# A change to a kernel

A Trainium2 kernel in Tile. Each change is traced through the code before it is run; then its result is given, and at the end why.

## The reference

~~~python
import numpy as np
def setup_inputs():
    batch, dim_i, dim_j, dim_k = 32, 256, 256, 128
    return {
        "x": np.random.randn(batch, dim_i).astype(np.float32),
        "y": np.random.randn(batch, dim_j).astype(np.float32),
        "weight": np.random.randn(dim_k, dim_i, dim_j).astype(np.float32),
    }
def reference(x: np.ndarray, y: np.ndarray, weight: np.ndarray) -> np.ndarray:
    return np.einsum('bi,bj,kij->bk', x, y, weight).astype(np.float32)
import numpy as _np_drawn
_drawn = setup_inputs
def setup_inputs():
    _np_drawn.random.seed(89404950)
    return _drawn()
~~~

## The kernel

This version passes the check below.

~~~python
from contextlib import ExitStack
import concourse.bass as bass
import concourse.tile as tile
from concourse import bass_utils, mybir
from concourse._compat import with_exitstack
UNITS = (
    tuple(range(0, 32, 4)),
    tuple(range(1, 32, 4)),
    (2, 10, 18, 26, 6, 22),
    (3, 11, 19, 27),
    (14, 30, 7),
    (15, 31),
    (23,),
)
LOADS = (
    (16,), (8, 24), (4, 12, 20, 28), tuple(range(1, 32, 4)), (2, 10, 18, 26),
    (6, 22), (3, 11, 19, 27), (14, 30), (7,), (15, 31),
)
LAST = ((0, 4), (4, 6), (6, 7), (7, 8))
BANKS = 8
@with_exitstack
def kernel_body(
    ctx: ExitStack,
    tc: tile.TileContext,
    x: bass.AP,
    y: bass.AP,
    weight: bass.AP,
    out: bass.AP,
):
    nc = tc.nc
    P = 128
    f32 = mybir.dt.float32
    bf16 = mybir.dt.bfloat16
    mult = mybir.AluOpType.mult
    add = mybir.AluOpType.add
    AX = mybir.AxisListType.X
    B, I = x.shape
    _, J = y.shape
    K, _, _ = weight.shape
    KK = P // B
    IP = P // KK
    IC = I // IP
    G = K // KK
    Q = P // 32
    assert KK * B == P and IP * KK == P and IC * IP == I and G * KK == K
    places = [g for unit in UNITS for g in unit]
    place_of = {g: i for i, g in enumerate(places)}
    assert sorted(places) == list(range(G)) and len(UNITS[-1]) == 1 and B == 32
    def sbuf(name, shape, dtype):
        return nc.alloc_sbuf_tensor(name, shape, dtype).ap()
    def rows_of(groups):
        step = G // len(groups)
        assert all(g == groups[0] + n * step for n, g in enumerate(groups))
        v = weight.rearrange("(u s) (ip ic) j -> s ip u (ic j)", s=step, ic=IC)
        return v[groups[0]]
    def w_of(groups):
        at = [place_of[g] for g in groups]
        step = at[1] - at[0] if len(at) > 1 else 1
        assert all(a == at[0] + n * step for n, a in enumerate(at))
        return w_sb[:, at[0]:at[-1] + 1:step, :]
    w_sb = sbuf("w_sb", [P, G, IC * J], bf16)
    w0 = sbuf("w0", [P, IC * J], f32)
    x_sb = sbuf("x_sb", [B, I], f32)
    y_sb = sbuf("y_sb", [B, J], f32)
    ident = sbuf("ident", [P, P], f32)
    mask = sbuf("mask", [P, KK], f32)
    yt = sbuf("yt", [B, J // 32, B], f32)
    y_rep = sbuf("y_rep", [B, J // 32, B, KK], f32)
    x_rep = sbuf("x_rep", [B, IC, IP, KK], f32)
    xt = sbuf("xt", [P, IC, B], f32)
    xblk = sbuf("xblk", [P, IC, B, KK], bf16)
    y4 = sbuf("y4", [P, J], f32)
    tmp = sbuf("tmp", [P, 2, max(map(len, UNITS)), J], f32)
    acc = sbuf("acc", [P, G], f32)
    ps = nc.alloc_psum_tensor("ps", [P, BANKS, 2, J], f32).ap()
    s_w = [nc.alloc_semaphore(f"w{load[0]}") for load in LOADS]
    sem_of = {g: s for s, load in zip(s_w, LOADS) for g in load}
    s_last = [nc.alloc_semaphore(f"wl{lo}") for lo, _ in LAST]
    s_w0 = nc.alloc_semaphore("w0f")
    s_x = nc.alloc_semaphore("x")
    s_y = nc.alloc_semaphore("y")
    s_pool = nc.alloc_semaphore("pool")
    s_act = nc.alloc_semaphore("act")
    s_pe = nc.alloc_semaphore("pe")
    s_dve = nc.alloc_semaphore("dve")
    s_fin = nc.alloc_semaphore("fin")
    s_out = nc.alloc_semaphore("out")
    sems = [*s_w, *s_last, s_w0, s_x, s_y, s_pool, s_act, s_pe, s_dve, s_fin]
    nums = [s.num for s in sems]
    assert nums == list(range(nums[0], nums[0] + len(nums)))
    for ins in (
        nc.sync.dma_start(out=w0, in_=rows_of((0,))).then_inc(s_w0, 16),
        nc.scalar.dma_start(out=x_sb, in_=x).then_inc(s_x, 16),
        nc.scalar.dma_start(out=y_sb, in_=y).then_inc(s_y, 16),
    ):
        tc.no_tile_sem_insts.add(ins.ins.name)
    tc.close()
    tc.compile()
    pool, act, v, pe, sp = nc.gpsimd, nc.scalar, nc.vector, nc.tensor, nc.sync
    for n, (load, s) in enumerate(zip(LOADS, s_w)):
        pool.dma_start(out=w_of(load), in_=rows_of(load)).then_inc(s, 16)
        if n == 1:
            pool.memset(ident, 0.0).then_inc(s_pool, 1)
            pool.affine_select(
                out=ident, in_=ident, compare_op=mybir.AluOpType.not_equal, fill=1.0,
                base=0, pattern=[[-1, P]], channel_multiplier=1,
            )._wait_ge(s_pool, 1).then_inc(s_pool, 1)
    for s, (lo, hi) in zip(s_last, LAST):
        pool.dma_start(
            out=w_sb[:, G - 1, lo * J:hi * J],
            in_=rows_of(UNITS[-1])[:, :, lo * J:hi * J],
        ).then_inc(s, 16)
    for h in range(2):
        lo, hi = h * IC * J // 2, (h + 1) * IC * J // 2
        c = act.copy(out=w_sb[:, place_of[0], lo:hi], in_=w0[:, lo:hi])
        if h == 0:
            c._wait_ge(s_w0, 16)
        c.then_inc(s_act, 1)
    n_dve = 0
    def done(ins):
        nonlocal n_dve
        n_dve += 1
        ins.then_inc(s_dve, 1)
        return n_dve
    t = done(v.tensor_copy(
        out=x_rep,
        in_=x_sb.rearrange("b (ip ic) -> b ic ip", ic=IC).unsqueeze(3)
        .to_broadcast([B, IC, IP, KK]),
    )._wait_ge(s_x, 16))
    for q in range(Q):
        c = v.transpose(
            out=xt[q * 32:(q + 1) * 32, :, :],
            in_=x_rep[:, :, q * IP // Q:(q + 1) * IP // Q, :],
        )
        if q == 0:
            c._wait_ge(s_dve, t)
        done(c)
    t = done(v.tensor_reduce(
        out=mask, in_=ident.rearrange("p (ip kk) -> p kk ip", kk=KK), axis=AX, op=add,
    )._wait_ge(s_pool, 2))
    for kk in range(KK):
        c = v.tensor_scalar(
            out=xblk[:, :, :, kk], in0=xt, scalar1=mask[:, kk:kk + 1],
            scalar2=None, op0=mult,
        )
        if kk == 0:
            c._wait_ge(s_dve, t)
        t_x = done(c)
    t = done(v.transpose(
        out=yt, in_=y_sb.rearrange("b (jb j) -> b jb j", j=32),
    )._wait_ge(s_y, 16))
    t = done(v.tensor_copy(
        out=y_rep, in_=yt.unsqueeze(3).to_broadcast([B, J // 32, B, KK]),
    )._wait_ge(s_dve, t))
    BQ = B // Q
    for q in range(Q):
        c = v.transpose(
            out=y4[q * 32:(q + 1) * 32, :].rearrange("p (jb j) -> p jb j", j=32),
            in_=y_rep[:, :, q * BQ:(q + 1) * BQ, :],
        )
        if q == 0:
            c._wait_ge(s_dve, t)
        t = done(c)
    v.wait_ge(s_dve, t)
    def product(out, lhsT, rhs, first, last, load):
        return pe.add_instruction(mybir.InstMatmult(
            name=nc.get_next_instruction_name(), engine=mybir.EngineType.PE,
            ins=[pe.lower_ap(rhs), pe.lower_ap(lhsT)], outs=[pe.lower_ap(out)],
            start_tensor_calc=first, stop_tensor_calc=last,
            tile_size=(P, P), tile_position=(0, 0), ldweights=load,
        ))
    pe.wait_ge(s_act, 2)
    pe.wait_ge(s_dve, t_x)
    at_dve = t_x
    n_pe = 0
    freed = [0] * BANKS
    landed = set()
    p0 = bank = 0
    held = None
    for u, unit in enumerate(UNITS):
        n_g = len(unit)
        n_b = (n_g + 1) // 2
        if bank + n_b > BANKS:
            bank = 0
        free = max(freed[bank:bank + n_b])
        if free > at_dve:
            pe.wait_ge(s_dve, free)
            at_dve = free
        up = (len(UNITS) - 1 - u) % 2 == 0
        order = range(IC) if up else range(IC - 1, -1, -1)
        for n_ic, ic in enumerate(order):
            for h in range(n_b):
                n = min(2, n_g - 2 * h)
                at = p0 + 2 * h
                need = [sem_of[g] for g in places[at:at + n] if g in sem_of]
                need = [s for n_s, s in enumerate(need)
                        if s.num not in landed and s not in need[:n_s]]
                if u == len(UNITS) - 1:
                    need = [s for s, (lo, _) in zip(s_last, LAST) if lo == ic]
                landed |= {s.num for s in need}
                for s in need[:-1]:
                    pe.wait_ge(s, 16)
                c = product(
                    ps[:, bank + h, :n, :],
                    xblk[:, ic, :, :].rearrange("p b kk -> p (b kk)"),
                    w_sb[:, at:at + n, ic * J:(ic + 1) * J],
                    first=(n_ic == 0), last=(n_ic == IC - 1), load=(held != ic),
                )
                held = ic
                if need:
                    c._wait_ge(need[-1], 16)
                if n_ic == IC - 1 and h == n_b - 1:
                    c.then_inc(s_pe, 1)
        n_pe += 1
        prod = tmp[:, u % 2, :n_g, :]
        sums = ps[:, bank:bank + n_b, :, :].rearrange("p a h j -> p (a h) j")[:, :n_g, :]
        if n_g > 1:
            t = done(v.tensor_tensor(
                out=prod, in0=sums, in1=y4.unsqueeze(1).to_broadcast([P, n_g, J]), op=mult,
            )._wait_ge(s_pe, n_pe))
            freed[bank:bank + n_b] = [t] * n_b
            lo = 0
            while lo < n_g:
                hi = lo + 1
                while hi < n_g and unit[hi] - unit[hi - 1] == unit[lo + 1] - unit[lo]:
                    hi += 1
                step = unit[lo + 1] - unit[lo] if hi - lo > 1 else 1
                c = v.tensor_reduce(
                    out=acc[:, unit[lo]:unit[hi - 1] + 1:step], in_=prod[:, lo:hi, :],
                    axis=AX, op=add,
                )
                if lo == 0:
                    c._wait_ge(s_dve, t)
                done(c)
                lo = hi
        else:
            done(v.tensor_tensor_reduce(
                out=prod[:, 0, :], in0=sums[:, 0, :], in1=y4, scale=1.0, scalar=0.0,
                op0=mult, op1=add, accum_out=acc[:, unit[0]:unit[0] + 1],
            )._wait_ge(s_pe, n_pe))
        bank += n_b
        p0 += n_g
    out_v = out.rearrange("b (kk g) -> b kk g", kk=KK)
    sp.dma_start(out=out_v, in_=acc)._wait_ge(s_dve, n_dve).then_inc(s_out, 16)
    sp.sem_inc(s_fin, 1)
    pool.wait_ge(s_fin, 1)
    pool.dma_reset(range(nums[0], nums[-1] + 1))
    pool.sem_clear(range(nums[0], nums[-1] + 1))
    sp.wait_ge(s_out, 16)
    sp.sem_clear(s_out)
_INS = ['x', 'y', 'weight']
_OUTS = [((32, 128), 'float32')]
def kernel(**inputs):
    import numpy as _np
    import concourse.bacc as _bacc
    import concourse.tile as _tile
    from concourse import mybir as _mybir
    from concourse.bass_utils import run_bass_kernel_spmd as _run
    nc = _bacc.Bacc("TRN2", target_bir_lowering=False, num_devices=1)
    arrays, args = {}, []
    for name in _INS:
        a = _np.ascontiguousarray(inputs[name])
        if a.dtype.kind in "iu":
            a = a.astype(_np.int64)
        arrays[f"in_{name}_dram"] = a
        args.append(nc.dram_tensor(f"in_{name}_dram", a.shape, _mybir.dt.from_np(a.dtype), kind="ExternalInput").ap())
    for i, (shape, dtype) in enumerate(_OUTS):
        dt = _mybir.dt.from_np(_np.dtype(dtype))
        args.append(nc.dram_tensor(f"out_{i}_dram", shape, dt, kind="ExternalOutput").ap())
    with _tile.TileContext(nc) as tc:
        kernel_body(tc, *args)
    r = _run(nc, [arrays], core_ids=[0])
    got = tuple(r.results[0][f"out_{i}_dram"] for i in range(len(_OUTS)))
    return got[0]
~~~

## The check

Each version is built for the chip and then run in the instruction-level simulator with its race detector on. The run must end, and the outputs must be finite and agree with the reference within bounds. A version can fail by a data race, a semaphore race, a deadlock, NaN or inf, wrong values, a read of memory that it has not written, or a refusal by the build. The simulator fills memory that was never written with NaN and refuses most reads of bytes that still belong to an earlier tile. Tile gives a tile its slot at its first write; tiles of one tag take their slots in the order in which the code first writes them, while other ready work may be reordered; a deadlock over slots is found when the kernel is built.

## Change 1, to the kernel above

~~~diff
--- before.py
+++ after.py
@@ -4,19 +4,31 @@
 from concourse import bass_utils, mybir
 from concourse._compat import with_exitstack
 UNITS = (
-    tuple(range(0, 32, 4)),
+    tuple(range(0, 32, 4)) + (2, 10, 18, 26, 6, 22),
     tuple(range(1, 32, 4)),
-    (2, 10, 18, 26, 6, 22),
     (3, 11, 19, 27),
-    (14, 30, 7),
+    (7, 23),
+    (14, 30),
     (15, 31),
-    (23,),
 )
 LOADS = (
-    (16,), (8, 24), (4, 12, 20, 28), tuple(range(1, 32, 4)), (2, 10, 18, 26),
-    (6, 22), (3, 11, 19, 27), (14, 30), (7,), (15, 31),
+    ((16,), 0, 8),
+    ((8, 24), 0, 8),
+    ((4, 12, 20, 28), 0, 8),
+    ((2, 10, 18, 26), 0, 8),
+    ((6, 22), 0, 8),
+    (tuple(range(1, 32, 4)), 0, 8),
+    ((3, 11, 19, 27), 0, 8),
+    ((7, 23), 0, 8),
+    ((14, 30), 0, 4),
+    ((14, 30), 4, 8),
+    ((15, 31), 0, 3),
+    ((15, 31), 3, 5),
+    ((15, 31), 5, 6),
+    ((15,), 6, 8),
+    ((31,), 6, 7),
+    ((31,), 7, 8),
 )
-LAST = ((0, 4), (4, 6), (6, 7), (7, 8))
 BANKS = 8
 @with_exitstack
 def kernel_body(
@@ -45,7 +57,7 @@
     assert KK * B == P and IP * KK == P and IC * IP == I and G * KK == K
     places = [g for unit in UNITS for g in unit]
     place_of = {g: i for i, g in enumerate(places)}
-    assert sorted(places) == list(range(G)) and len(UNITS[-1]) == 1 and B == 32
+    assert sorted(places) == list(range(G)) and len(UNITS[-1]) == 2 and B == 32
     def sbuf(name, shape, dtype):
         return nc.alloc_sbuf_tensor(name, shape, dtype).ap()
     def rows_of(groups):
@@ -73,9 +85,11 @@
     tmp = sbuf("tmp", [P, 2, max(map(len, UNITS)), J], f32)
     acc = sbuf("acc", [P, G], f32)
     ps = nc.alloc_psum_tensor("ps", [P, BANKS, 2, J], f32).ap()
-    s_w = [nc.alloc_semaphore(f"w{load[0]}") for load in LOADS]
-    sem_of = {g: s for s, load in zip(s_w, LOADS) for g in load}
-    s_last = [nc.alloc_semaphore(f"wl{lo}") for lo, _ in LAST]
+    s_w = [nc.alloc_semaphore(f"w{n}") for n in range(len(LOADS))]
+    sem_of = {
+        (g, ic): s
+        for s, (groups, lo, hi) in zip(s_w, LOADS) for g in groups for ic in range(lo, hi)
+    }
     s_w0 = nc.alloc_semaphore("w0f")
     s_x = nc.alloc_semaphore("x")
     s_y = nc.alloc_semaphore("y")
@@ -85,7 +99,7 @@
     s_dve = nc.alloc_semaphore("dve")
     s_fin = nc.alloc_semaphore("fin")
     s_out = nc.alloc_semaphore("out")
-    sems = [*s_w, *s_last, s_w0, s_x, s_y, s_pool, s_act, s_pe, s_dve, s_fin]
+    sems = [*s_w, s_w0, s_x, s_y, s_pool, s_act, s_pe, s_dve, s_fin]
     nums = [s.num for s in sems]
     assert nums == list(range(nums[0], nums[0] + len(nums)))
     for ins in (
@@ -97,19 +111,17 @@
     tc.close()
     tc.compile()
     pool, act, v, pe, sp = nc.gpsimd, nc.scalar, nc.vector, nc.tensor, nc.sync
-    for n, (load, s) in enumerate(zip(LOADS, s_w)):
-        pool.dma_start(out=w_of(load), in_=rows_of(load)).then_inc(s, 16)
+    for n, ((groups, lo, hi), s) in enumerate(zip(LOADS, s_w)):
+        pool.dma_start(
+            out=w_of(groups)[:, :, lo * J:hi * J],
+            in_=rows_of(groups)[:, :, lo * J:hi * J],
+        ).then_inc(s, 16)
         if n == 1:
             pool.memset(ident, 0.0).then_inc(s_pool, 1)
             pool.affine_select(
                 out=ident, in_=ident, compare_op=mybir.AluOpType.not_equal, fill=1.0,
                 base=0, pattern=[[-1, P]], channel_multiplier=1,
             )._wait_ge(s_pool, 1).then_inc(s_pool, 1)
-    for s, (lo, hi) in zip(s_last, LAST):
-        pool.dma_start(
-            out=w_sb[:, G - 1, lo * J:hi * J],
-            in_=rows_of(UNITS[-1])[:, :, lo * J:hi * J],
-        ).then_inc(s, 16)
     for h in range(2):
         lo, hi = h * IC * J // 2, (h + 1) * IC * J // 2
         c = act.copy(out=w_sb[:, place_of[0], lo:hi], in_=w0[:, lo:hi])
@@ -188,33 +200,37 @@
             at_dve = free
         up = (len(UNITS) - 1 - u) % 2 == 0
         order = range(IC) if up else range(IC - 1, -1, -1)
-        for n_ic, ic in enumerate(order):
-            for h in range(n_b):
-                n = min(2, n_g - 2 * h)
-                at = p0 + 2 * h
-                need = [sem_of[g] for g in places[at:at + n] if g in sem_of]
-                need = [s for n_s, s in enumerate(need)
-                        if s.num not in landed and s not in need[:n_s]]
-                if u == len(UNITS) - 1:
-                    need = [s for s, (lo, _) in zip(s_last, LAST) if lo == ic]
-                landed |= {s.num for s in need}
-                for s in need[:-1]:
-                    pe.wait_ge(s, 16)
-                c = product(
-                    ps[:, bank + h, :n, :],
-                    xblk[:, ic, :, :].rearrange("p b kk -> p (b kk)"),
-                    w_sb[:, at:at + n, ic * J:(ic + 1) * J],
-                    first=(n_ic == 0), last=(n_ic == IC - 1), load=(held != ic),
-                )
-                held = ic
-                if need:
-                    c._wait_ge(need[-1], 16)
-                if n_ic == IC - 1 and h == n_b - 1:
-                    c.then_inc(s_pe, 1)
-        n_pe += 1
+        steps = [
+            (ic, h, 2 * h, min(2, n_g - 2 * h)) for ic in order for h in range(n_b)
+        ]
+        last = u == len(UNITS) - 1
+        if last:
+            steps = steps[:6] + [(6, 0, 0, 1), (7, 0, 0, 1), (6, 0, 1, 1), (7, 0, 1, 1)]
+        for n_step, (ic, h, o, n) in enumerate(steps):
+            need = []
+            for g in unit[o:o + n]:
+                s = sem_of.get((g, ic))
+                if s is not None and s.num not in landed:
+                    landed.add(s.num)
+                    need.append(s)
+            for s in need[:-1]:
+                pe.wait_ge(s, 16)
+            c = product(
+                ps[:, bank + h, o - 2 * h:o - 2 * h + n, :],
+                xblk[:, ic, :, :].rearrange("p b kk -> p (b kk)"),
+                w_sb[:, p0 + o:p0 + o + n, ic * J:(ic + 1) * J],
+                first=(n_step < n_b), last=(n_step >= len(steps) - n_b),
+                load=(held != ic),
+            )
+            held = ic
+            if need:
+                c._wait_ge(need[-1], 16)
+            if n_step == len(steps) - 1 or (last and n_step == len(steps) - 3):
+                n_pe += 1
+                c.then_inc(s_pe, 1)
         prod = tmp[:, u % 2, :n_g, :]
         sums = ps[:, bank:bank + n_b, :, :].rearrange("p a h j -> p (a h) j")[:, :n_g, :]
-        if n_g > 1:
+        if not last:
             t = done(v.tensor_tensor(
                 out=prod, in0=sums, in1=y4.unsqueeze(1).to_broadcast([P, n_g, J]), op=mult,
             )._wait_ge(s_pe, n_pe))
@@ -234,10 +250,11 @@
                 done(c)
                 lo = hi
         else:
-            done(v.tensor_tensor_reduce(
-                out=prod[:, 0, :], in0=sums[:, 0, :], in1=y4, scale=1.0, scalar=0.0,
-                op0=mult, op1=add, accum_out=acc[:, unit[0]:unit[0] + 1],
-            )._wait_ge(s_pe, n_pe))
+            for n, g in enumerate(unit):
+                done(v.tensor_tensor_reduce(
+                    out=prod[:, n, :], in0=sums[:, n, :], in1=y4, scale=1.0, scalar=0.0,
+                    op0=mult, op1=add, accum_out=acc[:, g:g + 1],
+                )._wait_ge(s_pe, n_pe - 1 + n))
         bank += n_b
         p0 += n_g
     out_v = out.rearrange("b (kk g) -> b kk g", kk=KK)
~~~

### Trace

1. The diff, hunk by hunk.
- `UNITS`: six units of 14, 8, 4, 2, 2, 2 groups. `LOADS` becomes 16 triples (groups, ic range), and `LAST` goes. This touches the `w_sb` places, the `ps` banks and the size of `tmp`.
- Assert: the last unit has length 2.
- `s_w` has 16 semaphores, `sem_of` is keyed by (g, ic), and `s_last` is removed, also from `sems`.
- Pool loads slice columns `lo * J:hi * J`; the `LAST` loop goes.
- PE loop: a `steps` list, a special tail for the last unit, new `first`/`last` flags, two `s_pe` increments in the last unit.
- The DVE branch is chosen by `last`, with two `tensor_tensor_reduce` waiting on `n_pe - 1 + n`.

2. Constants. P=128, B=32, KK=4, IP=32, IC=8, G=32, J=256. `ps` is [128, 8, 2, 256] fp32, so `ps[:, b]` is 512 fp32, one 2 KiB bank. Places: 0,4,…,28 at 0–7; 2,10,18,26 at 8–11; 6,22 at 12–13; 1,5,…,29 at 14–21; 3,11,19,27 at 22–25; 7,23 at 26–27; 14,30 at 28–29; 15,31 at 30–31. All 32 groups appear once, and `(15, 31)` has length 2, so the assert holds.

3. Loads. Do the asserts in `rows_of` and `w_of` hold? (8,24): step 16, places 2 and 6. (4,12,20,28): step 8, places 1,3,5,7. (2,10,18,26): step 8, places 8–11. (6,22), (7,23), (14,30), (15,31): step 16, adjacent places. (16,), (15,), (31,): step 32, one place each. Each is regular.
Coverage: group 0 comes from `act.copy` of `w0`, awaited by `pe.wait_ge(s_act, 2)`. Groups 14 and 30 get ic 0–3 and 4–7. Group 15 gets 0–2, 3–4, 5, 6–7. Group 31 gets 0–2, 3–4, 5, 6, 7. No bytes are written twice or left out. Each DMA has its own semaphore, casts fp32 to bf16, and is issued from `pool`.

4. SBUF per partition. `w_sb` 131072, `w0` 8192, `x_sb` 1024, `y_sb` 1024, `ident` 512, `mask` 16, `yt` 1024, `y_rep` 4096, `x_rep` 4096, `xt` 1024, `xblk` 2048, `y4` 1024, `tmp` 2·14·256·4 = 28672, `acc` 128. The total is 183952 bytes, about 180 KiB, far under the roughly 208 KiB usable.

5. Banks and `freed`. The setup leaves `n_dve` at 16, with `t_x` = 10.
- u=0: n_b=7, banks 0–6. The product is tick 17. Reduces: 0…28 step 4 ends at hi=8 (2−28 ≠ 4), tick 18; 2…26 step 8, tick 19; 6,22 step 16, tick 20.
- u=1: 7+4 > 8, so banks 0–3; `free`=17 gives `pe.wait_ge(s_dve, 17)`. Ticks 21, 22.
- u=2: banks 4–5, `free`=17, already awaited. Ticks 23, 24.
- u=3: bank 6, `free`=17. Ticks 25, 26.
- u=4: bank 7 (7+1 is not above 8), never used before. Ticks 27, 28.
- u=5: 8+1 > 8, so bank 0; `free`=21 gives `pe.wait_ge(s_dve, 21)`.
Every reuse of a bank between units follows the DVE read of it.

6. `tmp` reuse. u=2 writes `tmp[:, 0, :4]`, read earlier by tick 18. Between them on the DVE queue, tick 22 waits `s_dve` ≥ 21, which needs ticks 1–21 complete, so tick 23 is covered. Likewise u=4 (read at 24, wait ≥ 25 at tick 26), u=3 (read at 22, wait ≥ 23) and u=5 (read at 26, wait ≥ 27 at tick 28). These close.

7. Weight waits in ordinary units. `up` is (5−u)%2==0, so u=0,2,4 run downward and u=1,3,5 upward. For u=0, ic=7: h=0 is (0,4), where `sem_of.get((0, 7))` is None and group 4 needs w2. h=1 is (8,12), needing w1; h=2 is (16,20), needing w0; h=4 needs w3; h=6 needs w4. For u=4, ic=7 waits on w9 and ic=3 on w8. Each semaphore is awaited at 16 before the first read. `first=(n_step < n_b)` marks the first matmul of each bank, and each bank holds one group of 512 columns.

8. Last unit, PE side. `order` is 0…7 with n_b=1, so `steps[:6]` is ic 0–5 over both halves of bank 0. The ten steps:
- n_step 0: `first`, waits w10. n_step 3 waits w11, n_step 5 waits w12.
- n_step 6: (6,0,0,1), half 0, group 15, waits w13.
- n_step 7: (7,0,0,1), half 0; this is `len(steps) - 3`, so `s_pe` becomes 6.
- n_step 8: (6,0,1,1), `ps[:, 0, 1:2, :]`, waits w14.
- n_step 9: half 1, waits w15, `s_pe` becomes 7.
Does accumulation survive? Only n_step 0 has `first`, and it writes all 512 columns and sets their bits. Steps 6–9 add onto them. Each half receives ic 0–7 once. `load=(held != ic)`: u=4 ends at ic 0 and u=5 starts at ic 0; later steps reload on each change. The sums are right.

9. Last unit, DVE side. After the loop `n_pe` = 7 (five units plus two). For n=0 the wait is `_wait_ge(s_pe, 6)`, met by n_step 7. For n=1 it is 7, met by n_step 9. The Trainium skill, "TensorE: Matmul & The Clock Gate", states that matmuls complete in program order, so each count names one point. The n=0 read of `sums[:, 0, :]` sees finished data in columns 0–255 of bank 0.

10. What else touches bank 0 during that read? n_steps 8 and 9 write `ps[:, 0, 1:2, :]`, columns 256–511 of the same bank, on all 128 partitions. Is either side ordered? Step 8 waits only on w14 and step 9 only on w15, both DMA semaphores. The last `s_dve` wait on PE is 21, while this read is tick 29. In the other direction, the read waits for `s_pe` ≥ 6, raised before steps 8 and 9. These instructions come after `tc.close()` and carry only the waits written on them. So the DVE read and two PE writes on bank 0 are unordered. The Trainium skill, "PSUM — Partial Sum Buffer", states that two engines on one bank and quadrant collide even at disjoint columns, and that guards go by bank, not by address. All four quadrants overlap here. This is a PSUM bank conflict.

11. Remaining places. `in0` is the single PSUM input of each reduce, with `y4` and `prod` in SBUF, which is legal. The two calls write different `prod` rows and `acc` columns 15 and 31. The store waits `s_dve` ≥ 30, after both. The semaphores stay contiguous, and their clear follows `s_fin`, raised behind that store's issue. The removed `s_last` waits are replaced by w10–w15. Every wait has an increment that reaches it, and there is no cycle.

12. Weighing. The build, space, loads, accumulation and semaphore counts all close. A fault remains, present in the program's ordering on every schedule: the n=0 `tensor_tensor_reduce` reads bank 0 with nothing ordering it against n_steps 8 and 9. The bytes are disjoint, so a pass is possible only if the detector compares addresses and not banks. The check counts a bank conflict as a data race, and that is the forecast.

Verdict before the run: it fails with a data race (chance of passing: 10 in 100).

### Result

The version failed with a data race.

~~~text
PsumBankConflict: PSUM bank conflict (core 0): DVE READ(ps) and the earlier PE WRITE(ps) both use PSUM bank 0, partitions 0-31, and nothing orders them: the earlier instruction is PE instruction #130 and engine DVE is only synchronized with PE instructions through #128.
Prior Instruction I-270 :  PE Matmult wait:S[w15]>=16 out=[dt.float32@ps_set+256:[[4096, 128], [1, 256]]] in=[dt.bfloat16@w_sb_set+65280:[[65536, 128], [1, 256]], dt.bfloat16@xblk_set+896:[[1024, 128], [1, 128]]] start_tensor_calc=False stop_tensor_calc=True tile_size=(128, 128) tile_position=(0, 0) ldweights=True  update:S[pe]++1
Current Instruction I-271 : DVE TENSOR_TENSOR_REDUCE wait:S[pe]>=6 out=[dt.float32@tmp_set+3584:[[7168, 128], [1, 256]], dt.float32@acc_set+15:[[32, 128], [1, 1]]] in=[dt.float32@ps_set:[[4096, 128], [1, 256]], dt.float32@y4_set:[[256, 128], [1, 256]], 0, 1] isa_opcode=174 verify=True op_name=TENSOR_TENSOR_REDUCE rd1_en=True subdim=0 shape=CustomDveShape.TTSS imm2=0.0 row=1 perf_max=0 stateful=False 
~~~

## Trying a fix

Step 10 found this fault. The prior instruction, PE #130, is n_step 9, waiting on `w15`; I-271 is the n=0 reduce, waiting on `s_pe` at 6, which reaches only #128, n_step 7. A repair that keeps the early reduce must give groups 15 and 31 separate banks.

~~~diff
--- before.py
+++ after.py
@@ -192,5 +192,7 @@
     for u, unit in enumerate(UNITS):
         n_g = len(unit)
-        n_b = (n_g + 1) // 2
+        last = u == len(UNITS) - 1
+        per = 1 if last else 2
+        n_b = (n_g + per - 1) // per
         if bank + n_b > BANKS:
             bank = 0
@@ -202,9 +204,8 @@
         order = range(IC) if up else range(IC - 1, -1, -1)
         steps = [
-            (ic, h, 2 * h, min(2, n_g - 2 * h)) for ic in order for h in range(n_b)
+            (ic, h, per * h, min(per, n_g - per * h)) for ic in order for h in range(n_b)
         ]
-        last = u == len(UNITS) - 1
         if last:
-            steps = steps[:6] + [(6, 0, 0, 1), (7, 0, 0, 1), (6, 0, 1, 1), (7, 0, 1, 1)]
+            steps = steps[:6 * n_b] + [(6, 0, 0, 1), (7, 0, 0, 1), (6, 1, 1, 1), (7, 1, 1, 1)]
         for n_step, (ic, h, o, n) in enumerate(steps):
             need = []
@@ -217,8 +218,8 @@
                 pe.wait_ge(s, 16)
             c = product(
-                ps[:, bank + h, o - 2 * h:o - 2 * h + n, :],
+                ps[:, bank + h, o - per * h:o - per * h + n, :],
                 xblk[:, ic, :, :].rearrange("p b kk -> p (b kk)"),
                 w_sb[:, p0 + o:p0 + o + n, ic * J:(ic + 1) * J],
-                first=(n_step < n_b), last=(n_step >= len(steps) - n_b),
+                first=(n_step < n_b), last=(ic == order[-1]),
                 load=(held != ic),
             )
@@ -253,5 +254,5 @@
             for n, g in enumerate(unit):
                 done(v.tensor_tensor_reduce(
-                    out=prod[:, n, :], in0=sums[:, n, :], in1=y4, scale=1.0, scalar=0.0,
+                    out=prod[:, n, :], in0=ps[:, bank + n, 0, :], in1=y4, scale=1.0, scalar=0.0,
                     op0=mult, op1=add, accum_out=acc[:, g:g + 1],
                 )._wait_ge(s_pe, n_pe - 1 + n))
~~~

Group 15 now fills bank 0 and group 31 bank 1, so the n=0 reduce shares no bank with the last two matmuls. The last unit has 16 steps; `len(steps) - 3` is 13, group 15 at ic 7, so the `s_pe` counts stay 6 and 7. Steps 0 and 1 open one bank each, and `freed` gives 21 for both. The new risk is a slip in the indices or flags; these recount cleanly, so a pass is likely. Chance of passing: 93 in 100.

The patched version passed the check.

The run confirms that the patched version has no fault that the check finds; it was not run on a chip. The patch cures the fault and adds no wait. It gives up the paired matmuls of ic 0–5: the last unit issues 16 instead of ten. Whether the new `last=(ic == order[-1])` was needed is unproven, since no run tested it alone. Separate banks are not the only cure of the bank conflict that keeps the early reduce, as the text before the run has it: n_step 8 could instead wait for that reduce's `s_dve` increment, which orders both later matmuls after the read (not run, so whether that version would pass the check is unproven).

## Why change 1 failed

The deciding rule is in the Trainium skill, "PSUM — Partial Sum Buffer": two engines on one bank and quadrant collide even at disjoint columns.

Before the change, the last unit was group 23 alone, and its reduce waited for its bank's final matmul.

A chip would be harmed whenever the accesses overlap in time: by that page, status 1004 and mostly wrong reads (not run).

The trace in hindsight. Step 10 decided it and holds, on the `s_pe` counts of steps 8 and 9. Its claim that the instructions "carry only the waits written on them" rested on builder behaviour; the waits printed on I-270 and I-271 confirm it for that pair. The doubt in step 12 is settled: the detector compares banks, not addresses. No second fault was named, and the patched version showed none.

To carry over. When a change lets VectorE or ScalarE start reading a PSUM result before the unit's last matmul, list the matmuls issued after the awaited increment and check that each one that writes the same bank and quadrant waits for that read; disjoint columns give no protection.
